# A change to a kernel

A Trainium2 kernel in raw Bass. Each change is traced through the code before it is run; then its result is given, and at the end why.

## The inputs

From the reference program:

~~~python
D_MODEL = 1024
BATCH = 1
SEQ = 256
DEPTH = 1
NSA_WIDTH = D_MODEL // 2
POOL_WIDTH = D_MODEL // 4
SGU_WIDTH = D_MODEL // 4
MIX_WIDTH = NSA_WIDTH + POOL_WIDTH + SGU_WIDTH
NSA_HEADS = 8
NSA_KV_GROUPS = 2
HEADS_PER_GROUP = NSA_HEADS // NSA_KV_GROUPS
HEAD_DIM = NSA_WIDTH // NSA_HEADS
KV_WIDTH = NSA_KV_GROUPS * HEAD_DIM
GATE_WIDTH = NSA_HEADS * 3
CMP_STRIDE = 16
CMP_LEN = 2 * CMP_STRIDE
CMP_HIDDEN = 2 * HEAD_DIM
SEL_BLOCK = 64
SEL_TOPK = 16
N_LOCAL_SEL = 2
SEL_RATIO = SEL_BLOCK // CMP_STRIDE
SEL_AGG = (1.0, 2.0, 2.0, 2.0, 1.0)
FORCE_SCORE = 1e9
WINDOW = 512
Q_BLOCK = 128
REL_BUCKETS = 32
REL_MAX_DIST = 1024
POOL_WINDOWS = (2, 4, 8, 16)
POOL_GROUPS = len(POOL_WINDOWS)
POOL_CH = POOL_WIDTH // POOL_GROUPS
SGU_GROUPS = 4
SGU_CH = SGU_WIDTH // SGU_GROUPS
SGU_CHUNK = 128
IN_WIDTHS = (NSA_WIDTH, KV_WIDTH, KV_WIDTH, KV_WIDTH, KV_WIDTH, KV_WIDTH, KV_WIDTH,
             GATE_WIDTH, POOL_WIDTH, SGU_WIDTH, SGU_WIDTH)
MEM_LEN = 256
def setup_inputs(seed=0):
    out = dict(first_inputs(seed))
    for name, value in second_inputs(seed + 1).items():
        if name != "x":
            out[name + "_2"] = value
    return out
def setup_inputs(seed=0):
    import zlib
    import numpy as np
    out = dict(_drawn_inputs(seed))
    spreads = {}
    factors = {'cmp_b1': 8.0,
     'cmp_b2': 8.0,
     'sgu_norm_b': 8.0,
     'conv_b': 6.794,
     'norm_mix_2': 5.807,
     'gdn_norm_2': 8.0,
     'dsa_q_norm_2': 8.0,
     'dsa_k_norm_2': 8.0,
     'conv_dw_b_2': 8.0,
     'conv_ln_g_2': 64.0,
     'conv_ln_b_2': 43.938,
     'norm_mem_2': 8.0,
     'norm_cross_2': 8.0,
     'xa_q_norm_2': 8.0,
     'xa_k_norm_2': 8.0,
     'norm_mlp_2': 15.185}
    for name, (base, spread) in spreads.items():
        noise = np.random.default_rng([zlib.crc32(name.encode()), seed]).standard_normal(out[name].shape)
        drawn = base * np.exp(spread * noise) if base else spread * noise
        out[name] = __import__('jax').numpy.asarray(drawn.astype(out[name].dtype))
    for name, factor in factors.items():
        out[name] = (out[name] * factor).astype(out[name].dtype)
    return out
~~~

## The kernel

This version passes the check below. Parts that the changes do not touch are left out, as marked.

~~~python
from contextlib import ExitStack
import numpy as np
import concourse.bass as bass
from concourse import mybir
F32 = mybir.dt.float32
F32R = mybir.dt.float32r
ALU = mybir.AluOpType
ACT = mybir.ActivationFunctionType
AX = mybir.AxisListType.X
P = 128
SEQ = 256
TT = SEQ // P
D = 1024
KD = D // P
EPS = 1e-6
MASKED = -1e30
LARGEST = 3.4e38
HEADS = 8
GROUPS = 2
HG = HEADS // GROUPS
HEAD_ORDER = tuple(g * HG + i for i in range(HG) for g in range(GROUPS))
DK = 64
CMP_STRIDE = 16
CMP_LEN = 32
NCMP = SEQ // CMP_STRIDE - 1
# ... lines 26 to 29 left out
POOL_WINDOWS = (2, 4, 8, 16)
REL_BUCKETS = 32
# ... lines 32 to 37 stand in the diff
DSA_HEADS = 4
DSA_TOPK = 64
# ... lines 40 to 45 left out
def t5_bucket(dist):
# ... lines 47 to 49 left out
    scale = np.float32(np.log(REL_MAX_DIST / exact))
# ... lines 51 to 53 left out
    at, out = 0, {}
# ... lines 55 to 58 left out
PAR, NPAR = columns([
# ... lines 60 to 62 left out
    ("conv_w", FFN_PAIRS * 6), ("conv_b", FFN_PAIRS * 2), ("gdn_conv", 48), ("a_log", 1), ("dt_bias", 1),
    ("gdn_norm", 1), ("w_qb", 512), ("w_qi", 512), ("w_kvb", 128), ("dq_norm", 1), ("dk_norm", 1),
    ("conv_dw", 2 * CONV_TAPS), ("dw_b", 2), ("ln_g", 2), ("ln_b", 2), ("xq_norm", 1), ("xk_norm", 1),
# ... lines 66 to 74 stand in the diff
EPS_VALUES = [EPS, 64 * EPS, P * EPS, 0, 0, 0, 0, 0]
GAIN = {n: i for i, n in enumerate(["mix", "memkv", "mem", "ffn", "mix2", "mem2", "cross", "mlp"])}
def shape_constants():
    c = np.zeros((P, NCON), np.float32)
    def put(name, a):
        lo, hi = CON[name]
        c[:a.shape[0], lo:hi] = a.reshape(a.shape[0], hi - lo)
    i = np.arange(P)
    row, col = i[:, None], i[None, :]
    same = row // CHUNK == col // CHUNK
    r64, c64 = row % CHUNK, np.arange(CHUNK)[None, :]
    put("ident", np.eye(P))
    put("neg_half", np.full((P, 8), -0.5))
# ... lines 88 to 104 stand in the diff
    counts = np.zeros((P, 2, SEQ), np.float32)
# ... lines 106 to 113 stand in the diff
    h = np.zeros((REL_BUCKETS + 1, DIST_COLS), np.float32)
    h[np.where(dist < 0, REL_BUCKETS, t5_bucket(dist)), np.arange(DIST_COLS)] = 1
# ... lines 116 to 137 left out
NORMED = [(n, t, half) for n in ("mix", "memkv", "mem", "mem2", "ffn", "mix2", "cross", "mlp") for t in range(TT)
# ... lines 139 to 141 left out
def plan():
    tiles = []
# ... lines 144 to 151 left out
    tiles.extend((n,) for n in ("q0", "q1", "bias_row", "kcvc", "kskw", "vsvw", "gates_parts", "pool", "gates", "u"))
# ... lines 153 to 156 left out
        tiles.extend(("cmp_s", t, g) for g in range(GROUPS))
# ... lines 158 to 173 left out
    tiles.extend((n,) for n in ("ug0", "ug1", "cq", "ck", "ab_parts", "dq", "dqi", "dk", "abw", "ab"))
# ... lines 175 to 184 left out
    tiles.extend((n, t) for n in ("gu", "gw") for t in range(TT))
# ... lines 186 to 194 left out
            tiles.extend(("row_all", "xk", i) for i in range(2))
# ... lines 196 to 215 left out
    for j in range(MLP_UNITS + MLP_LAG):
        if j < MLP_UNITS:
            units.append(("m1", j))
        if j >= MLP_LAG:
            units.append(("m2", j - MLP_LAG))
    fills = [("s", t, h) for t in range(TT) for h in HEAD_ORDER]
    pairs = ("o", "xq_sums", "ga", "row_d", "kA", "vA")
    for product in ("mv", "o", "out", "wo", "down", "il", "ga", "row_l", "row_d", "ln_mean", "kA", "dl", "vA", "dpT", "out2",
                    "xq_sums", "xwo", "m2"):
        fills += [(product, i) for i in range(1 if product == "ln_mean" else 2 if product in pairs else 4)]
    return tiles, units, fills
def block_kernel(nc, a, out):
    ctx = ExitStack()
    with ctx:
# ... lines 230 to 235 left out
        with nc.sbuf_tensor("x_normed", [P, TT, D], F32) as xn:
# ... lines 237 to 240 left out
        par = sb("par", [P, NPAR])
# ... lines 242 to 247 left out
        with nc.sbuf_tensor("arena", [P, ARENA], F32) as arena:
# ... lines 249 to 255 left out
        def parc(name):
            return par[:, PAR[name][0]:PAR[name][1]]
        def conc(name):
            return con[:, CON[name][0]:CON[name][1]]
        def cut(at, *shape):
            n = int(np.prod(shape))
            assert at + n <= ARENA
            v = arena[:, at:at + n]
            if len(shape) == 1:
                return v
            names = "abcd"[:len(shape)]
            return v.rearrange(f"p ({' '.join(names)}) -> p {' '.join(names)}", **dict(zip(names, shape)))
# ... lines 268 to 273 left out
        def eps_col(v):
            k = CON["eps"][0] + EPS_VALUES.index(v)
            return con[:, k:k + 1]
        ident = conc("ident")
        gains = parc("gains").rearrange("p (s k) -> p s k", k=KD)
        tiles, units, fills = plan()
# ... lines 280 to 282 left out
        tile_full = sem("tile_full")
        tile_read = [sem(f"tile_read{b}") for b in range(NB)]
        acc_full = sem("acc_full")
        acc_read = sem("acc_read")
        unit_loaded = [sem(f"unit_loaded{s}") for s in range(RING)]
        unit_spent = sem("unit_spent")
        def bank(name):
            return banks[TILE[name] % NB]
        def full(name):
            return tile_full, TILE[name] + 1
        def drained(name):
            return tile_read[TILE[name] % NB], TILE[name] // NB + 1
        def reader(name):
            return tile_read[TILE[name] % NB]
        def acc(name):
            return accs[FILL[name] % 4]
        def acc_filled(name):
            return acc_full, FILL[name] + 1
        def acc_drained(name):
            return acc_read, FILL[name] + 1
# ... lines 303 to 354 left out
        rstd_ready = sem("rstd_ready")
# ... lines 356 to 358 left out
        normed = sem("x_normed_ready")
# ... lines 360 to 402 left out
        softplus_ln = sem("softplus_ln_ready")
        decay_sum = sem("decay_summed")
        decay_exp = sem("decay_exps_ready")
        rows_ready = sem("gate_rows_ready")
# ... lines 407 to 424 left out
        qT = cut(0, 4, SEQ)
        toeplitz = cut(1024, HEADS, SEQ)
        pairs = cut(3072, 2, GROUPS, SEQ)
# ... lines 428 to 507 left out
        dsq = cut(2432, 2, SEQ)
        dsk = cut(2944, SEQ)
        w_idx = cut(3968, TT, 4)
        gate_parts = cut(15872, SEQ)
        ab_parts = cut(11840, SEQ)
# ... lines 513 to 527 left out
        gate_rows = cut(15424, 4, SEQ)
        row_tmp = cut(17472, 2, SEQ)
        gate_cols = cut(18496, TT, 4, GDN_HEADS)
# ... lines 531 to 536 stand in the diff
        xv = post_gain[:, :].rearrange("p (s n) -> p s n", s=TT)
        bke, kdec, bv, u_n, wT = [[cut(1024 * i + 512 * t, GDN_HEADS, P) for t in range(TT)] for i in range(5, 10)]
        pair_of = [cut(512 * t, GDN_HEADS, 2, CHUNK) for t in range(TT)]
        qkT = [cut(3200 + 256 * t, GDN_HEADS, CHUNK) for t in range(TT)]
        invT = [cut(2048 + 512 * t, GDN_HEADS, P) for t in range(TT)]
        gamma = [cut(9728 + 256 * t, GDN_HEADS, CHUNK) for t in range(TT)]
        step_s = [[cut(8192 + 512 * n + 256 * t, GDN_HEADS, CHUNK) for t in range(TT)] for n in range(2)]
        l2_sq = xn[:, :, :].rearrange("p t d -> p (t d)").rearrange("p (h t) -> p h t", h=8)
        oT = cut(2048, GDN_HEADS, SEQ)
        o_sq = cut(0, GDN_HEADS, SEQ)
# ... lines 547 to 554 left out
        low_half = [cut(2048 + 512 * i, 2, SEQ) for i in range(2)]
        relu2_s = [cut_split(16448 + 1024 * i, 2, 2, SEQ) for i in range(3)]
# ... lines 557 to 563 stand in the diff
            squared.remove(((post, 1), 0))
            squared.insert(squared.index(((stage, 0), 0)), ((post, 1), 0))
        SQUARED = {n: i + 1 for i, n in enumerate(squared)}
# ... lines 567 to 570 left out
        def stat(name, j=0):
            c = 2 * STATI[name] + j
            return stats[:, c:c + 1]
# ... lines 574 to 604 left out
        def cols(w, lo, n):
            return w[:, :, lo:lo + n]
        def rows(w, i, n=2):
            return w.rearrange("(k p) c -> p k c", p=P)[:, n * i:n * i + n, :]
        def source(u):
# ... lines 610 to 620 left out
            kind, i = u
# ... lines 622 to 644 left out
        def _(sp):
            def load(u):
# ... lines 647 to 650 left out
                shape, src = source(u)
# ... lines 652 to 676 left out
            def link(ins):
                chain[0] += 1
                ins.then_inc(pool_chain, 1)
                pool.wait_ge(pool_chain, chain[0])
# ... lines 681 to 774 left out
                pool.tensor_copy(pair_of[t][:, :, 1, :], conc("block_eye").unsqueeze(1).broadcast_to([P, GDN_HEADS, CHUNK])
                                 ).then_inc(first_eye, 1)
# ... lines 777 to 806 left out
        def _(act):
            chain = [0]
            def link(ins):
                chain[0] += 1
                ins.then_inc(act_chain, 1)
                act.wait_ge(act_chain, chain[0])
# ... lines 813 to 820 left out
            def drain(name, dst, src, func=ACT.Copy, **kw):
                act.wait_ge(*full(name))
                return act.activation(dst, src, func, **kw)
# ... lines 824 to 853 left out
            drain(("kcvc",), kcvcT, halves(("kcvc",))).then_inc(reader(("kcvc",)), 1)
            act.wait_ge(*full(("normT", "mix", 1, 1)))
            act.dma_start(xn[:, :, :], a["mem"].rearrange("(t p) d -> p t d", p=P)).then_inc(mem_in, 16)
            act.wait_ge(*drained(("kcvc",)))
            for g in range(GROUPS):
                src = kcvcT[DK * g:DK * g + DK]
                act.dma_start(pairs[0:DK, :, g, :], src).then_inc(shifted_in, 16)
                act.dma_start(pairs[DK:P, :, g, 0:SEQ - 1], src[:, :, 1:SEQ]).then_inc(shifted_in, 16)
            high_parts(upto("pool"))
            drain(("kskw",), keysT, halves(("kskw",))).then_inc(reader(("kskw",)), 1)
            high_parts(upto("u"))
            drain(("vsvw",), values.rearrange("p j t d -> p t j d"),
                  bank(("vsvw",))[:, :].rearrange("p (t j d) -> p t j d", t=TT, j=2)).then_inc(reader(("vsvw",)), 1)
            drain(("gates_parts",), gate_parts, bank(("gates_parts",))[:, 0:SEQ]).then_inc(reader(("gates_parts",)), 1)
            high_parts(upto("v"))
            drain(("gates",), gates.rearrange("p t h b -> p t (h b)"),
                  bank(("gates",))[:, 0:48].rearrange("p (t n) -> p t n", t=TT), ACT.Sigmoid).then_inc(reader(("gates",)), 1)
            act.wait_ge(mem_in, 16)
# ... lines 872 to 880 stand in the diff
                  ).then_inc(reader(("cmp_parts",)), 1)
            high_rows("memkv")
# ... lines 883 to 888 left out
            drain(("v",), v_g, halves(("v",)), ACT.Gelu_apprx_tanh).then_inc(reader(("v",)), 1)
            high_parts(upto(("mk", 1)))
            def head_exps(t, first, end):
                for n in range(first, end):
                    h = HEAD_ORDER[n]
                    act.wait_ge(first_max, HEADS * t + n + 1)
                    act.wait_ge(*acc_drained(("s", t, h)))
                    for j in range(2):
                        ins = act.activation(probs[t][h][:, j, :], probs[t][h][:, j, :], ACT.Exp, scale=-1.0,
                                             bias=soft[:, t, 0, h, j + 1:j + 2], accum_out=soft[:, t, 1, h, j + 1:j + 2])
# ... lines 899 to 974 left out
            for hp in range(2):
# ... lines 976 to 978 left out
                for t in range(TT):
                    act.wait_ge(neg_max, TT + 2 * hp + t + 1)
                    for j in range(2):
                        h = 2 * hp + j
                        ins = act.activation(mprobs[t][:, h, :], bank(("ms", t, hp))[:, SEQ * j:SEQ * j + SEQ], ACT.Exp,
                                             bias=msoft[:, t, 0, h:h + 1], accum_out=msoft[:, t, 1, h:h + 1])
# ... lines 985 to 1007 left out
            def last_tap(j):
                if j >= 3:
                    act.wait_ge(gated, j - 2)
                for g in range(2):
                    act.wait_ge(*drained(("up_half", j, g)))
                    ins = act.activation(conv[j % 3][:, g, :], up_sum[j % 2][:, g, :], ACT.Identity,
                                         scale=cw[:, j, g, 2:3], bias=cb[:, j, g:g + 1])
# ... lines 1015 to 1064 left out
            drain(("ck",), ckvT, bank(("ck",))[:, 0:SEQ])
            act.activation(kidxT, bank(("ck",))[:, SEQ:512], ACT.Copy).then_inc(reader(("ck",)), 1)
            high_parts(upto(("qkv", 1)))
            drain(("ab_parts",), ab_parts, bank(("ab_parts",))[:, 0:SEQ]).then_inc(reader(("ab_parts",)), 1)
            drain(("dq",), dqT, halves(("dq",))).then_inc(reader(("dq",)), 1)
            drain(("dqi",), dqiT, halves(("dqi",))).then_inc(reader(("dqi",)), 1)
            drain(("dk",), dkT, bank(("dk",))[:, 0:SEQ])
            act.activation(dv, bank(("dk",))[:, SEQ:SEQ + P].rearrange("p (t d) -> p t d", t=TT), ACT.Copy
# ... lines 1073 to 1087 stand in the diff
            for i in range(2):
                act.wait_ge(*drained(("xk", i)))
                act.activation(xk_sq[:, 2 * i:2 * i + 2, :], xkT[:, 2 * i:2 * i + 2, :], ACT.Square)
            gconv = parc("gdn_conv").rearrange("p (c w) -> p c w", w=4)
            def gdn_last_tap(i):
                name = ("qkv", i)
                act.wait_ge(*full(name))
                for c in range(2):
                    ins = act.activation(qkv[:, 2 * i + c, :], bank(name)[:, SEQ * c:SEQ * c + SEQ], ACT.Copy,
                                         scale=gconv[:, 2 * i + c, 3:4])
# ... lines 1098 to 1103 left out
            for t in range(TT):
                for par in range(2):
                    f = ("il", 2 * t + par)
                    n = P * (t + 1)
                    act.wait_ge(*acc_filled(f))
# ... lines 1109 to 1121 stand in the diff
                high_parts(upto(("qkv", i)) + 2)
                if i == 5:
# ... lines 1124 to 1126 left out
                if i == 1:
                    for n in range(2):
                        drain(("dr", n), exp_decay[:, 2 * n:2 * n + 2, :], halves(("dr", n)), ACT.Exp
                              ).then_inc(reader(("dr", n)), 1)
                    for t in range(TT):
                        f = ("ga", t)
                        act.wait_ge(*acc_filled(f))
                        act.activation(gamma[t], acc(f)[:, 0:SEQ].rearrange("p (h i) -> p h i", h=GDN_HEADS),
                                       ACT.Exp).then_inc(acc_read, 1)
                gdn_silu(i - 1)
                if i < 4:
                    joint_terms(*((27, 29), (29, 30), (30, CONV_TAPS))[i - 1])
                if i == 4:
                    act.wait_ge(silu_done, 4)
# ... lines 1141 to 1144 left out
            drain(("z", 0), zT[:, 0:2, :], halves(("z", 0)), ACT.Silu).then_inc(reader(("z", 0)), 1)
            drain(("z", 1), zT[:, 2:4, :], halves(("z", 1)), ACT.Silu).then_inc(reader(("z", 1)), 1)
            high_parts(upto(("out2", MIX_ORDER[0])))
            act.wait_ge(*acc_drained(("ln_mean", 0)))
            act.activation(conv_sq, conv_y, ACT.Square).then_inc(conv_sq_ready, 1)
            name = ("ln_var",)
            drain(name, conv_sq[:, 0, :], bank(name)[:, 0:SEQ], ACT.Sqrt, scale=1.0 / SEQ, bias=eps_col(EPS)
# ... lines 1152 to 1159 left out
            def sparse_exps(t):
                for par in range(2):
                    act.wait_ge(d_max, 2 * t + par + 1)
                    act.wait_ge(*acc_drained(("dl", 2 * t + par)))
                    for j in range(2):
                        h = 2 * j + par
                        ins = act.activation(dprobs[t][:, h, :], dprobs[t][:, h, :], ACT.Exp, scale=-1.0,
                                             bias=dsoft[:, t, 0, h:h + 1],
# ... lines 1168 to 1193 left out
            for c in range(2):
                ins = act.activation(mixT[:, 6 + c, :], conv_y[:, c, :], ACT.Silu, scale=parc("ln_g")[:, c:c + 1],
                                     bias=parc("ln_b")[:, c:c + 1])
# ... lines 1197 to 1272 left out
        def _(dve):
            chain = [0]
            def link(ins):
                chain[0] += 1
                ins.then_inc(dve_chain, 1)
                dve.wait_ge(dve_chain, chain[0])
# ... lines 1279 to 1288 left out
            def summed(name):
                dve.wait_ge(squares, SQUARED[name, 1])
                dve.scalar_tensor_tensor(out=stat(name), in0=stat(name), scalar=D * EPS, in1=stat(name, 1), op0=ALU.add,
                                         op1=ALU.add).then_inc(sums_ready, 1)
# ... lines 1293 to 1364 left out
            def score_heads(t, first, end):
                n = P * (t + 1)
                for h in HEAD_ORDER[first:end]:
# ... lines 1368 to 1375 left out
                    ins.then_inc(acc_read, 1)
            def compressed_scores(t):
                for g in range(GROUPS):
# ... lines 1379 to 1381 left out
                    dve.tensor_tensor(cmp_p[:, t, hs, 0:NCMP],
                                      bank(name)[:, 0:HG * NCMP].rearrange("p (h c) -> p h c", h=HG),
                                      cmp_bias[:, t, hs, :], ALU.add).then_inc(reader(name), 1)
                dve.wait_ge(*drained(("cmp_s", t, 0)))
                dve.wait_ge(*drained(("cmp_s", t, 1)))
                link(dve.tensor_reduce(soft[:, t, 0, :, 0], cmp_p[:, t, :, 0:NCMP], AX, ALU.max))
                link(dve.tensor_scalar(soft[:, t, 0, :, 0], soft[:, t, 0, :, 0], MASKED / 2, -1.0, ALU.max, ALU.mult))
                dve.tensor_tensor(cmp_p[:, t, :, 0:NCMP], cmp_p[:, t, :, 0:NCMP],
                                  soft[:, t, 0, :, 0:1].broadcast_to([P, HEADS, NCMP]), ALU.add).then_inc(neg_max, 1)
# ... lines 1391 to 1396 stand in the diff
                    low_rows("memkv", t, half)
            low_parts(upto(("mk", 0)))
            score_heads(1, 0, 4)
            for t in range(TT):
                dve.wait_ge(*drained(("v",)))
                link(dve.bn_stats(v_moments[:, t, :], v_g[:, t, :]))
                dve.bn_aggr(stats[:, 2 * STATI[("sgu", t)]:2 * STATI[("sgu", t)] + 2], v_moments[:, t, :]).then_inc(sgu_stat, 1)
# ... lines 1404 to 1604 left out
            def conv_taps(first, end):
                y = conv_y[:, 0, :]
                for w in range(first, end):
                    src = y_pad[:, 0, w:w + SEQ]
# ... lines 1609 to 1625 left out
            def gdn_taps(i):
                name = ("qkv", i)
                dve.wait_ge(tap3, i + 1)
                for s in (1, 2, 3):
                    for c in range(2):
                        o = qkv[:, 2 * i + c, s:SEQ]
                        ins = dve.scalar_tensor_tensor(out=o, in0=bank(name)[:, SEQ * c:SEQ * c + SEQ - s],
                                                       scalar=gconv[:, 2 * i + c, 3 - s:4 - s], in1=o, op0=ALU.mult,
                                                       op1=ALU.add)
# ... lines 1635 to 1654 stand in the diff
                            ).then_inc(reader(("cols",)), 1)
            low_parts(upto(("qkv", 3)))
            dve.wait_ge(*drained(("abw",)))
            for t in range(TT):
                for par in range(2):
                    dve.wait_ge(*acc_drained(("il", 2 * t + par)))
# ... lines 1661 to 1681 left out
            def row_inverse(tag):
                roots = ROOTS[tag][2]
# ... lines 1684 to 1719 left out
            dve.wait_ge(*acc_filled(f))
# ... lines 1721 to 1723 left out
            ins.then_inc(acc_read, 1)
# ... lines 1725 to 1731 left out
                return bank(name)[:, 0:SEQ].rearrange("p (h i) -> p h i", h=GDN_HEADS)
            for kind in ("kk", "qk"):
                for t in range(TT):
                    name = (kind, t)
                    dve.wait_ge(*full(name))
                    dve.wait_ge(*acc_drained(("ga", t)))
                    dve.tensor_tensor(pair_of[t][:, :, 0, :] if kind == "kk" else qkT[t], blocks_of(name), gamma[t], ALU.mult
                                      ).then_inc(reader(name), 1)
            topk_rounds(1, 2)
            def keys_by_token(t):
                f = ("kA", t)
                dve.wait_ge(*drained(("cols",)))
                dve.wait_ge(*acc_filled(f))
                dve.tensor_tensor(bke[t], acc_heads(f), col(t, 1), ALU.mult)
                dve.tensor_tensor(kdec[t], acc_heads(f), col(t, 2), ALU.mult).then_inc(acc_read, 1)
            def values_by_token(t):
                f = ("vA", t)
                dve.wait_ge(*acc_filled(f))
                dve.tensor_tensor(bv[t], acc_heads(f), col(t, 0), ALU.mult).then_inc(acc_read, 1)
            def conv_scaled():
                dve.wait_ge(*drained(("ln_var",)))
                link(dve.reciprocal(conv_sq[:, 0, :], conv_sq[:, 0, :]))
                dve.tensor_tensor(conv_y, conv_y, conv_sq[:, 0:1, :].broadcast_to([P, 2, SEQ]), ALU.mult).then_inc(conv_norm, 1)
# ... lines 1755 to 1787 left out
            signs = conc("signs").rearrange("p (l i) -> p l i", l=LEVELS)
# ... lines 1789 to 1880 left out
            scale_tile("cross", 0)
            turned_tile("cross", 0)
# ... lines 1883 to 1885 left out
            scale_tile("cross", 1)
            turned_tile("cross", 1)
# ... lines 1888 to 1891 left out
                dve.tensor_scalar(xq_root[:, hp], acc(("xq_sums", hp))[:, 0:4].rearrange("p (t j) -> p t j", t=TT),
                                  P * EPS, None, ALU.add).then_inc(acc_read, 1)
# ... lines 1894 to 1973 left out
        def _(pe):
            def open_tile(name):
                i = TILE[name]
                if i >= NB:
                    pe.wait_ge(tile_read[i % NB], i // NB)
                return banks[i % NB]
# ... lines 1980 to 2002 left out
            def summed(lo, n):
                return conc("sum_parts")[:, lo:lo + n]
# ... lines 2005 to 2185 left out
            def head_rows(h):
                return slice(DK * (h // HG), DK * (h // HG) + DK)
# ... lines 2188 to 2214 left out
            def compress_out():
# ... lines 2216 to 2221 left out
                for j in range(4):
                    for g in range(GROUPS):
                        ins = pe.matmul(ps[32 * j:32 * j + NCMP, 64 + DK * g:64 + DK * g + DK],
                                        cmp_hT[:, 1, NCMP * g:NCMP * g + NCMP], w2[:, 1, :], start=True, stop=True)
# ... lines 2226 to 2237 stand in the diff
                        score_pair(0, i)
            def within_v(step):
# ... lines 2240 to 2455 left out
            ins.then_inc(tile_full, 1)
# ... lines 2457 to 2467 stand in the diff
                pe.wait_ge(acc_read, FILL[f] - 3)
                return acc(f)
            pe.wait_ge(*drained(("dqi",)))
            for t in range(TT):
                for par in range(2):
# ... lines 2473 to 2478 left out
                    ins.then_inc(acc_full, 1)
            split_pair(("qkv", 1), "mix2")
            def pick_row(p, n=P):
# ... lines 2482 to 2516 stand in the diff
            def sum_rows(ps, row, group, squared, start=False, stop=False):
                return pe.matmul(ps[32 * group:32 * group + 32, 0:SEQ], row, squared, start=start, stop=stop)
            def row_col(i):
# ... lines 2520 to 2550 stand in the diff
            for c in range(2):
                ins = pe.matmul(ps[:, 0:SEQ], conc("ones"), conv_y[:, c, :], start=(c == 0), stop=(c == 1))
            ins.then_inc(acc_full, 1)
            qT2, kT2, vT2 = qkv[:, 0:4, :], qkv[:, 4:8, :], qkv[:, 8:12, :]
            pe.wait_ge(*acc_drained(("row_l", 3)))
# ... lines 2556 to 2579 left out
            def sparse_probs(t):
                pe.wait_ge(d_weighed, t + 1)
                for par in range(2):
# ... lines 2583 to 2587 left out
                    ins.then_inc(acc_full, 1)
            def sparse_mixed():
                ps = open_tile(("do",))
                pe.wait_ge(*acc_drained(("dpT", 3)))
# ... lines 2592 to 2597 left out
            def four(name, lhs, rhs):
                ps = open_tile(name)
# ... lines 2600 to 2605 stand in the diff
            key_products("qk", qT2)
            by_token("kA", kT2)
# ... lines 2608 to 2670 left out
            for n in range(NCHUNK):
# ... lines 2672 to 2694 left out
                if n:
                    for h in range(GDN_HEADS):
                        pe.matmul(ps[:, CHUNK * h:CHUNK * h + CHUNK], state[(n - 1) % 2][:, h, :],
                                  qeT[:, h, CHUNK * n:CHUNK * n + CHUNK], start=(h == 0), stop=False)
                for h in range(GDN_HEADS):
                    ins = pe.matmul(ps[:, CHUNK * h:CHUNK * h + CHUNK], v_new[r, h, :], qkT[t][r, h, :],
# ... lines 2701 to 2725 stand in the diff
                             lambda n, p, kk, t: act_s["out2"][p][:, 2 * pair[n] + kk, P * t:P * t + P],
                             lambda n: low_there(("mix", "out2", pair[n])), lambda: rows_T("cross", 0))
# ... lines 2728 to 2733 left out
                    ins = token_tile_of_pair(ps, "cross", ("xq", 0), t, c)
            ins.then_inc(tile_full, 1)
            rows_split("cross")
            def cross_sums(hp):
# ... lines 2738 to 2743 left out
                ins.then_inc(acc_full, 1)
# ... lines 2745 to 2848 left out
    both = {}
# ... lines 2850 to 2912 left out
~~~

## The check

Each version is built for the chip and then run in the instruction-level simulator with its race detector on. The run must end, and the outputs must be finite and agree with the reference within bounds. A version can fail by a data race, a semaphore race, a deadlock, NaN or inf, wrong values, a read of memory that it has not written, or a refusal by the build. The simulator fills memory that was never written with NaN and refuses most reads of bytes that still belong to an earlier tile.

## Change 1, to the kernel above

~~~diff
--- before.py
+++ after.py
@@ -32,6 +32,7 @@
 REL_MAX_DIST = 1024
 DIST_COLS = 2 * SEQ
 GDN_HEADS = 4
+GATES = 64
 CHUNK = 64
 NCHUNK = SEQ // CHUNK
 LEVELS = 6
@@ -66,9 +67,9 @@
 ])
 CON, NCON = columns([
     ("ident", 128), ("neg_half", 8), ("eps", 8), ("root_scale", 1), ("root_bias", 1), ("pick_col", 64),
-    ("signs", LEVELS * CHUNK), ("block_eye", CHUNK), ("later", CHUNK), ("neg_pick", 4), ("half_col", 32), ("block_ones", 128),
+    ("signs", LEVELS * CHUNK), ("block_eye", CHUNK), ("later", CHUNK), ("neg_pick", 4), ("half_col", 34), ("block_ones", 128),
     ("ones", 128), ("inv_count", 512), ("chunk_keep", SEQ),
-    ("sum_parts", 32),
+    ("sum_parts", 40),
 ])
 CON_FIRST = CON["root_bias"][1]
 PAR_FIRST = PAR["gains"][1]
@@ -88,17 +89,19 @@
     put("eps", np.tile(np.array(EPS_VALUES, np.float32), (P, 1)))
     c[:, CON["pick_col"][0] + 32] = 1
     kind, group = i % 32, i // 32
-    sparse = (kind == 3) | (kind == 4)
-    put("root_scale", np.where(kind == 0, P, np.where(kind == 2, 1 / P, np.where(sparse & (group == 2), 1 / 64, 1)))[:, None])
-    put("root_bias", np.where(kind == 0, P * EPS, np.where(sparse & (group < 2), 64 * EPS, EPS))[:, None])
-    put("half_col", (np.arange(32)[None, :] == 3 + row // 64).astype(np.float32))
+    queries = (kind < 2) & (group < 2)
+    cross = ((kind == 2) | (kind == 7)) & (group % 2 == 1)
+    sparse = (kind > 2) & (kind < 7)
+    put("root_scale", np.where(queries, P, np.where(cross, 1 / P, np.where(sparse & (group == 2), 1 / 64, 1)))[:, None])
+    put("root_bias", np.where(queries, P * EPS, np.where(sparse & (group == 0), 64 * EPS, EPS))[:, None])
+    put("half_col", (np.arange(34)[None, :] == 5 + row // 64).astype(np.float32))
     put("signs", np.stack([
         (r64 == c64).astype(np.float32)
         - ((r64 // (2 * n) == c64 // (2 * n)) & (r64 % (2 * n) >= n) & (c64 % (2 * n) < n))
         for n in (2 ** level for level in range(LEVELS))], 1))
     put("block_eye", (r64 == c64).astype(np.float32))
     put("later", np.where(c64 >= r64, 0, MASKED))
-    put("neg_pick", -(row == np.arange(4)[None, :]).astype(np.float32))
+    put("neg_pick", -(row % 32 == np.arange(4)[None, :]).astype(np.float32))
     put("block_ones", same.astype(np.float32))
     put("ones", np.ones((P, P)))
     t = np.arange(SEQ)
@@ -106,8 +109,8 @@
     for g, w in enumerate(POOL_WINDOWS):
         counts[64 * (g % 2):64 * (g % 2) + 64, g // 2] = np.float32(1) / np.minimum(t + 1, w).astype(np.float32)
     put("inv_count", counts)
-    put("chunk_keep", np.tile((t % CHUNK != 0).astype(np.float32), (4, 1)))
-    put("sum_parts", np.tile(np.eye(32), (4, 1)))
+    put("chunk_keep", np.tile((t % CHUNK != 0).astype(np.float32), (GATES, 1)))
+    put("sum_parts", np.tile(np.eye(32), (4, 2))[:, 0:40])
     return c
 def bucket_one_hots():
     dist = np.arange(DIST_COLS) - (SEQ - 1)
@@ -531,6 +534,8 @@
         state = [cut(at, GDN_HEADS, P) for at in (18528, 512)]
         v_new = cut(19040, GDN_HEADS, P)
         a_rate = cut(19552, 1)
+        gate_par = cut(19554, 2)
+        head_params = par[0:4, PAR["a_log"][0]:PAR["dt_bias"][1]]
         kbT = cut(20480, GDN_HEADS, SEQ)
         qeT = cut(21504, GDN_HEADS, SEQ)
         exp_decay = hT[:, 0:GDN_HEADS, :]
@@ -557,7 +562,7 @@
         xk_sq = mixT[:, 0:4, :]
         root_rows = cut(17984, 2, SEQ)
         ROOTS = {"all": (conc("root_scale"), conc("root_bias"), root_rows[:, 0, :]),
-                 "o": (1.0 / P, eps_col(EPS), root_rows[:, 1, :])}
+                 "o": (1.0 / P, eps_col(EPS)[0:64], root_rows[0:64, 1, :])}
         STATI = {n: i for i, n in enumerate(STATS)}
         squared = [(n, j) for n in STATS if n[0] != "sgu" for j in range(2 if n in SUMMED else 1)]
         for post, stage in BY_TILE[:3]:
@@ -872,9 +877,8 @@
             for t in range(TT):
                 square(("memkv", t), xn[:, t, :])
             drain(("pool",), pool_a[:, :, 16:272], halves(("pool",))).then_inc(reader(("pool",)), 1)
-            for t in range(TT):
-                act.wait_ge(rstd_ready, STATI[("memkv", t)] + 1)
-                act.activation(xn[:, t, :], xn[:, t, :], ACT.Copy, scale=stat(("memkv", t))).then_inc(normed, 1)
+            act.wait_ge(rstd_ready, STATI[("memkv", 0)] + 1)
+            act.activation(xn[:, 0, :], xn[:, 0, :], ACT.Copy, scale=stat(("memkv", 0))).then_inc(normed, 1)
             drain(("u",), uT, halves(("u",)), ACT.Gelu_apprx_tanh).then_inc(reader(("u",)), 1)
             high_parts(upto(("mk", 0)))
             drain(("cmp_parts",), cmp_parts, bank(("cmp_parts",))[:, 0:2 * P].rearrange("p (v d) -> p v d", v=2)
@@ -1073,15 +1077,17 @@
                            ).then_inc(reader(("dk",)), 1)
             name = ("abw",)
             drain(name, w_idx, bank(name)[:, 0:8].rearrange("p (t n) -> p t n", t=TT), ACT.Copy, scale=1.0 / 16
-                  ).then_inc(reader(name), 1)
+                  )
+            act.activation(gate_par[0:GATES, :], bank(name)[0:GATES, 8:10], ACT.Copy).then_inc(reader(name), 1)
             act.wait_ge(rows_cleared, 1)
-            drain(("ab",), row_tmp[0:4, 0, :], bank(("ab",))[0:4, 0:SEQ], ACT.Identity, bias=parc("dt_bias")[0:4, :])
-            act.activation(gate_rows[0:4, 0, :], bank(("ab",))[0:4, SEQ:512], ACT.Sigmoid).then_inc(reader(("ab",)), 1)
+            act.wait_ge(*drained(name))
+            drain(("ab",), row_tmp[0:GATES, 0, :], bank(("ab",))[0:GATES, 0:SEQ], ACT.Identity, bias=gate_par[0:GATES, 1:2])
+            act.activation(gate_rows[0:GATES, 0, :], bank(("ab",))[0:GATES, SEQ:512], ACT.Sigmoid).then_inc(reader(("ab",)), 1)
             act.wait_ge(*drained(("ab",)))
-            link(act.activation(row_tmp[0:4, 1, :], row_tmp[0:4, 0, :], ACT.Abs))
-            link(act.activation(row_tmp[0:4, 1, :], row_tmp[0:4, 1, :], ACT.Exp, scale=-1.0))
-            act.activation(a_rate[0:4, :], parc("a_log")[0:4, :], ACT.Exp)
-            act.activation(row_tmp[0:4, 1, :], row_tmp[0:4, 1, :], ACT.Ln, bias=1.0).then_inc(softplus_ln, 1)
+            link(act.activation(row_tmp[0:GATES, 1, :], row_tmp[0:GATES, 0, :], ACT.Abs))
+            link(act.activation(row_tmp[0:GATES, 1, :], row_tmp[0:GATES, 1, :], ACT.Exp, scale=-1.0))
+            act.activation(a_rate[0:GATES, :], gate_par[0:GATES, 0:1], ACT.Exp)
+            act.activation(row_tmp[0:GATES, 1, :], row_tmp[0:GATES, 1, :], ACT.Ln, bias=1.0).then_inc(softplus_ln, 1)
             act.wait_ge(*drained(("dk",)))
             act.activation(dsq, dqT, ACT.Square)
             act.activation(dsk, dkT, ACT.Square)
@@ -1109,13 +1115,13 @@
                     act.activation(relu_l[t][par], acc(f)[:, 0:2 * n].rearrange("p (j s) -> p j s", j=2), ACT.Relu
                                    ).then_inc(acc_read, 1)
             act.wait_ge(decay_sum, 1)
-            link(act.activation(row_tmp[0:4, 0, :], gate_rows[0:4, 3, :], ACT.Exp))
-            act.activation(gate_rows[0:4, 2, :], gate_rows[0:4, 2, :], ACT.Exp).then_inc(decay_exp, 1)
+            link(act.activation(row_tmp[0:GATES, 0, :], gate_rows[0:GATES, 3, :], ACT.Exp))
+            act.activation(gate_rows[0:GATES, 2, :], gate_rows[0:GATES, 2, :], ACT.Exp).then_inc(decay_exp, 1)
             joint_terms(25, 27)
             def row_root(tag):
                 scale, bias, roots = ROOTS[tag]
                 name = ("row_sum", tag)
-                drain(name, roots, bank(name)[:, 0:SEQ], ACT.Sqrt, scale=scale, bias=bias).then_inc(reader(name), 1)
+                drain(name, roots, bank(name)[0:roots.shape[0], 0:SEQ], ACT.Sqrt, scale=scale, bias=bias).then_inc(reader(name), 1)
             for i in range(1, 6):
                 if i == 1:
                     gdn_last_tap(1)
@@ -1391,6 +1397,9 @@
             score_heads(0, 0, 4)
             low_parts(upto("v"))
             score_heads(0, 4, HEADS)
+            dve.wait_ge(rstd_ready, STATI[("memkv", 1)] + 1)
+            dve.wait_ge(normed, NORMED.index(("memkv", 0, 0)) + 1)
+            dve.tensor_scalar(xn[:, 1, :], xn[:, 1, :], stat(("memkv", 1)), None, ALU.mult).then_inc(normed, 1)
             drain_norm("memkv")
             for t in range(TT):
                 for half in range(2):
@@ -1635,20 +1644,20 @@
                     if s < 3:
                         link(ins)
                 ins.then_inc(reader(name), 1)
-            u_row, ln_row = row_tmp[0:4, 0, :], row_tmp[0:4, 1, :]
-            dec, last_less = gate_rows[0:4, 3, :], gate_rows[0:4, 2, :]
+            u_row, ln_row = row_tmp[0:GATES, 0, :], row_tmp[0:GATES, 1, :]
+            dec, last_less = gate_rows[0:GATES, 3, :], gate_rows[0:GATES, 2, :]
             dve.wait_ge(softplus_ln, 1)
             link(dve.scalar_tensor_tensor(out=ln_row, in0=u_row, scalar=0.0, in1=ln_row, op0=ALU.max, op1=ALU.add))
-            link(dve.tensor_scalar(ln_row, ln_row, a_rate[0:4, :], -1.0, ALU.mult, ALU.mult))
-            link(dve.tensor_tensor_scan(dec, conc("chunk_keep")[0:4, :], ln_row, 0.0, ALU.mult, ALU.add))
+            link(dve.tensor_scalar(ln_row, ln_row, a_rate[0:GATES, :], -1.0, ALU.mult, ALU.mult))
+            link(dve.tensor_tensor_scan(dec, conc("chunk_keep")[0:GATES, :], ln_row, 0.0, ALU.mult, ALU.add))
             def by_chunk(v):
                 return v.rearrange("p (n i) -> p n i", n=NCHUNK)
-            dve.tensor_tensor(by_chunk(last_less), by_chunk(dec)[:, :, CHUNK - 1:CHUNK].broadcast_to([4, NCHUNK, CHUNK]),
+            dve.tensor_tensor(by_chunk(last_less), by_chunk(dec)[:, :, CHUNK - 1:CHUNK].broadcast_to([GATES, NCHUNK, CHUNK]),
                               by_chunk(dec), ALU.subtract).then_inc(decay_sum, 1)
             gdn_taps(0)
             low_parts(upto(("qkv", 2)))
             dve.wait_ge(decay_exp, 1)
-            dve.tensor_tensor(gate_rows[0:4, 1, :], gate_rows[0:4, 0, :], u_row, ALU.mult).then_inc(rows_ready, 1)
+            dve.tensor_tensor(gate_rows[0:GATES, 1, :], gate_rows[0:GATES, 0, :], u_row, ALU.mult).then_inc(rows_ready, 1)
             gdn_taps(1)
             dve.wait_ge(*full(("cols",)))
             dve.tensor_copy(gate_cols, bank(("cols",))[:, 0:32].rearrange("p (t k h) -> p t k h", t=TT, k=4)
@@ -2226,12 +2235,13 @@
                 ins.then_inc(tile_full, 1)
             def compressed_heads(t):
                 pe.wait_ge(*drained(("cmp_kv",)))
-                for g in range(GROUPS):
-                    ps = open_tile(("cmp_s", t, g))
-                    for i in range(HG):
-                        ins = pe.matmul(ps[:, NCMP * i:NCMP * i + NCMP], qT[head_rows(HG * g), i, P * t:P * t + P],
+                tiles_of = [open_tile(("cmp_s", t, g)) for g in range(GROUPS)]
+                for i in range(HG):
+                    for g in range(GROUPS):
+                        ins = pe.matmul(tiles_of[g][:, NCMP * i:NCMP * i + NCMP], qT[head_rows(HG * g), i, P * t:P * t + P],
                                         cmp_kT[head_rows(HG * g), :], start=True, stop=True)
-                    ins.then_inc(tile_full, 1)
+                        if i == HG - 1:
+                            ins.then_inc(tile_full, 1)
             def within_u(step):
                 if step == 11:
                     for i in range(2, 4):
@@ -2457,11 +2467,16 @@
             pe.wait_ge(*drained(("ab_parts",)))
             ps = open_tile(("abw",))
             for t in range(TT):
-                ins = pe.matmul(ps[:, 4 * t:4 * t + 4], ab_parts[:, P * t:P * t + P], summed(8, 4), start=True, stop=True)
+                pe.matmul(ps[:, 4 * t:4 * t + 4], ab_parts[:, P * t:P * t + P], summed(8, 4), start=True, stop=True)
+            for g in range(2):
+                ins = pe.matmul(ps[32 * g:32 * g + 32, 8:10], ident[0:4, 2 * g:2 * g + 32],
+                                head_params, start=True, stop=True)
             ins.then_inc(tile_full, 1)
             ps = open_tile(("ab",))
             for n in range(2):
-                ins = pe.matmul(ps[0:4, SEQ * n:SEQ * n + SEQ], summed(4 * n, 4), ab_parts, start=True, stop=True)
+                for g in range(2):
+                    ins = pe.matmul(ps[32 * g:32 * g + 32, SEQ * n:SEQ * n + SEQ], summed(4 * n + 2 * g, 32), ab_parts,
+                                    start=True, stop=True)
             ins.then_inc(tile_full, 1)
             split_pair(("qkv", 0), "mix2")
             def open_acc(f):
@@ -2482,35 +2497,48 @@
                 return ident[:, p:p + 1].broadcast_to([P, n])
             def in_chunk(half):
                 return slice(CHUNK * half, CHUNK * half + CHUNK)
+            def group_rows(g):
+                return slice(32 * g, 32 * g + 32)
+            def pick_in_group(g, r, n=P):
+                return ident[group_rows(g), 32 * g + r:32 * g + r + 1].broadcast_to([32, n])
             def gate_row(tag, kind):
-                for i in range(2):
-                    ps = open_tile((tag, i))
+                tiles_of = [open_tile((tag, i)) for i in range(2)]
+                for j in range(2):
+                    for i in range(2):
+                        ins = pe.matmul(tiles_of[i][:, SEQ * j:SEQ * j + SEQ], pick_in_group(i, j), gate_rows[group_rows(i), kind, :],
+                                        start=True, stop=True)
+                        if j:
+                            ins.then_inc(tile_full, 1)
+            def decay_differences():
+                tiles_of = [open_acc(("ga", t)) for t in range(TT)]
+                for ps in tiles_of:
+                    pe.matmul(ps[:, 0:SEQ].rearrange("p (h i) -> p h i", h=GDN_HEADS), ident,
+                              conc("later").unsqueeze(1).broadcast_to([P, GDN_HEADS, CHUNK]), start=True, stop=False)
+                for turn in range(2):
                     for j in range(2):
-                        ins = pe.matmul(ps[:, SEQ * j:SEQ * j + SEQ], pick_row(2 * i + j), gate_rows[:, kind, :],
-                                        start=True, stop=True)
-                    ins.then_inc(tile_full, 1)
-            def decay_differences(t):
-                ps = open_acc(("ga", t))
-                pe.matmul(ps[:, 0:SEQ].rearrange("p (h i) -> p h i", h=GDN_HEADS), ident,
-                          conc("later").unsqueeze(1).broadcast_to([P, GDN_HEADS, CHUNK]), start=True, stop=False)
-                for h in range(GDN_HEADS):
-                    for half in range(2):
-                        dec = gate_rows[:, 3, P * t + CHUNK * half:P * t + CHUNK * half + CHUNK]
-                        o = ps[in_chunk(half), CHUNK * h:CHUNK * h + CHUNK]
-                        pe.matmul(o, pick_row(h, CHUNK), dec, start=False, stop=False)
-                        ins = pe.matmul(o, dec, conc("neg_pick")[:, h:h + 1].broadcast_to([P, CHUNK]), start=False,
-                                        stop=(h == GDN_HEADS - 1))
-                ins.then_inc(acc_full, 1)
+                        for half in range(2):
+                            for t in range(TT):
+                                g = (t + turn) % 2
+                                h = 2 * g + j
+                                at = P * t + CHUNK * half
+                                dec = gate_rows[group_rows(g), 3, at:at + CHUNK]
+                                o = tiles_of[t][in_chunk(half), CHUNK * h:CHUNK * h + CHUNK]
+                                pe.matmul(o, pick_in_group(g, j, CHUNK), dec, start=False, stop=False)
+                                ins = pe.matmul(o, dec, conc("neg_pick")[group_rows(g), j:j + 1].broadcast_to([32, CHUNK]),
+                                                start=False, stop=(turn == 1 and j == 1))
+                                if turn == 1 and j == 1 and half == 1:
+                                    ins.then_inc(acc_full, 1)
             pe.wait_ge(decay_sum, 1)
             gate_row("dr", 3)
-            for t in range(TT):
-                decay_differences(t)
+            decay_differences()
             pe.wait_ge(rows_ready, 1)
             ps = open_tile(("cols",))
+            heads_at = ident[0:GATES, 0:GATES].rearrange("p (g c) -> p g c", g=2)[:, :, 0:2]
             for t in range(TT):
                 for kind in range(4):
                     at = 16 * t + 4 * kind
-                    ins = pe.transpose(ps[:, at:at + 4], gate_rows[0:4, kind, P * t:P * t + P], ident[0:4, 0:4])
+                    ins = pe.transpose(ps[:, at:at + 4].rearrange("p (g c) -> p g c", g=2), gate_rows[0:GATES, kind, P * t:P * t + P],
+                                       heads_at)
             ins.then_inc(tile_full, 1)
             for i in range(2, 6):
                 split_pair(("qkv", i), "mix2")
@@ -2520,31 +2548,35 @@
                 return conc("pick_col")[:, 32 - i:64 - i]
             pe.wait_ge(row_squares, 1)
             ps = open_tile(("row_sum", "all"))
-            for i, squared in enumerate((l2_sq[:, 0:4, :], l2_sq[:, 4:8, :])):
-                for q in range(4):
-                    sum_rows(ps, row_col(i), q, squared[:, q, :], start=(i == 0))
-            for q, squared in enumerate((dsq[:, 0, :], dsq[:, 1, :], dsk)):
-                sum_rows(ps, conc("half_col"), q, squared)
-            for q in range(4):
-                ins = sum_rows(ps, row_col(2), q, xk_sq[:, q, :], stop=True)
-            ins.then_inc(tile_full, 1)
+            half_col = conc("half_col")
+            for j in range(2):
+                for g in range(4):
+                    sum_rows(ps, row_col(j), g, l2_sq[:, 2 * g + j, :], start=(j == 0))
+            sum_rows(ps, half_col[:, 2:34], 0, dsq[:, 0, :])
+            sum_rows(ps, row_col(2), 1, xk_sq[:, 0, :])
+            sum_rows(ps, half_col[:, 2:34], 2, dsk, stop=True)
+            sum_rows(ps, row_col(2), 3, xk_sq[:, 2, :])
+            sum_rows(ps, half_col[:, 0:32], 0, dsq[:, 1, :], stop=True)
+            sum_rows(ps, row_col(7), 1, xk_sq[:, 1, :], stop=True)
+            sum_rows(ps, row_col(7), 3, xk_sq[:, 3, :], stop=True).then_inc(tile_full, 1)
             split_pair(("z", 0), "mix2")
             pe.wait_ge(row_roots["all"], 1)
             roots = ROOTS["all"][2]
-            for i in range(4):
-                ps = open_acc(("row_l", i))
-                for j in range(2):
-                    h = 2 * i + j
-                    ins = pe.matmul(ps[:, SEQ * j:SEQ * j + SEQ], pick_row(32 * (h % 4) + h // 4), roots, start=True, stop=True)
-                ins.then_inc(acc_full, 1)
-            for i, groups in enumerate(((0, 1), (2,))):
-                ps = open_acc(("row_d", i))
-                for n, q in enumerate(groups):
-                    for half in range(2):
-                        ins = pe.matmul(ps[in_chunk(half), SEQ * n:SEQ * n + SEQ], pick_row(32 * q + 3 + half, CHUNK), roots,
-                                        start=True, stop=True)
-                ins.then_inc(acc_full, 1)
+            tiles_of = [open_acc(("row_l", i)) for i in range(4)]
+            for j in range(2):
+                for i in range(4):
+                    ins = pe.matmul(tiles_of[i][:, SEQ * j:SEQ * j + SEQ], pick_in_group(i, j), roots[group_rows(i), :],
+                                    start=True, stop=True)
+                    if j:
+                        ins.then_inc(acc_full, 1)
             gate_row("br", 0)
+            tiles_of = [open_acc(("row_d", i)) for i in range(2)]
+            for i, n, half in ((0, 0, 0), (1, 0, 0), (0, 0, 1), (0, 1, 0), (0, 1, 1), (1, 0, 1)):
+                g = 2 * i
+                ins = pe.matmul(tiles_of[i][in_chunk(half), SEQ * n:SEQ * n + SEQ], pick_in_group(g, 3 + 2 * n + half, CHUNK),
+                                roots[group_rows(g), :], start=True, stop=True)
+                if half and n == 1 - i:
+                    ins.then_inc(acc_full, 1)
             split_pair(("z", 1), "mix2")
             pe.wait_ge(conv_joint, CONV_TAPS - SINGLE_TAPS)
             ps = open_acc(("ln_mean", 0))
@@ -2600,6 +2632,14 @@
                 for h in range(GDN_HEADS):
                     ins = pe.matmul(ps[:, P * h:P * h + P], lhs(h), rhs(h), start=True, stop=True)
                 ins.then_inc(tile_full, 1)
+            def broadcast_rows(name, groups, rows, src):
+                tiles_of = [open_tile((*name, i)) for i in range(2)]
+                for j in range(2):
+                    for i, g in enumerate(groups):
+                        ins = pe.matmul(tiles_of[i][:, SEQ * j:SEQ * j + SEQ], pick_in_group(g, rows[j]), src[group_rows(g), :],
+                                        start=True, stop=True)
+                        if j:
+                            ins.then_inc(tile_full, 1)
             for i in range(2):
                 pe.wait_ge(*drained(("br", i)))
             key_products("kk", kbT)
@@ -2701,25 +2741,17 @@
                                     start=(n == 0 and h == 0), stop=(h == GDN_HEADS - 1))
                 ins.then_inc(tile_full, 1)
                 if n == 2:
-                    for i in range(2):
-                        ps = open_tile(("row_all", "xk", i))
-                        for j in range(2):
-                            ins = pe.matmul(ps[:, SEQ * j:SEQ * j + SEQ], pick_row(32 * (2 * i + j) + 2), roots,
-                                            start=True, stop=True)
-                        ins.then_inc(tile_full, 1)
+                    broadcast_rows(("row_all", "xk"), (1, 3), (2, 7), roots)
             out2_part(2)
             pe.wait_ge(row_squares, 2)
             ps = open_tile(("row_sum", "o"))
-            for q in range(4):
-                ins = sum_rows(ps, row_col(0), q, o_sq[:, q, :], start=True, stop=True)
+            for j in range(2):
+                for g in range(2):
+                    ins = sum_rows(ps, row_col(j), g, o_sq[:, 2 * g + j, :], start=(j == 0), stop=(j == 1))
             ins.then_inc(tile_full, 1)
             out2_part(4)
             pe.wait_ge(row_roots["o"], 1)
-            for i in range(2):
-                ps = open_tile(("row_all", "o", i))
-                for j in range(2):
-                    ins = pe.matmul(ps[:, SEQ * j:SEQ * j + SEQ], pick_row(32 * (2 * i + j)), ROOTS["o"][2], start=True, stop=True)
-                ins.then_inc(tile_full, 1)
+            broadcast_rows(("row_all", "o"), (0, 1), (0, 1), ROOTS["o"][2])
             out2_part(len(out2_steps))
             pair = MIX_ORDER[2:]
             split_last_units([("out2", c) for c in pair], False,
~~~

### Trace

1. Hunks in order.
- Constants: `GATES = 64`; `half_col` 32→34, `sum_parts` 32→40; `root_scale`, `root_bias`, `neg_pick`, `chunk_keep` refilled.
- Buffers: `gate_par` at arena 19554..19556, `head_params` in `par`; `ROOTS["o"]` cut to 64 partitions.
- ACT/DVE: memkv tile 1 scaling moves from ACT to DVE, with `normed`.
- ACT: `abw` gains columns 8:10; gate rows grow from 4 to 64 partitions; `row_root` slices by `roots.shape[0]`.
- DVE: gate arithmetic on 64 rows.
- PE: `compressed_heads` interleaved; `abw`, `ab`, `gate_row`, `decay_differences`, `cols`, `row_sum`, `row_l`, `row_d`, `row_all` use 32-row groups; `row_d` moves behind `gate_row("br", 0)`.

2. `root_scale`/`root_bias` against the sums. `l2_sq[:, 2 * g + j, :]` goes to group g, row j: q heads 0..3 in groups 0,1; k heads in groups 2,3. `queries` gives P and P·EPS exactly there. `half_col[:, 2:34]` has a one where m+2 = 5+half, so rows 3,4; `half_col[:, 0:32]` gives rows 5,6. Thus dsq0 and dsq1 fill rows 3..6 of group 0 (scale 1, bias 64·EPS), dsk rows 3,4 of group 2 (1/64, EPS). xk is in rows 2 and 7 of groups 1 and 3 (1/P, EPS). These match the old formulas. Unused rows sum to zero and get a positive bias, so the root stays nonzero. Slice `row_col(7)` is 25:57 of 64 columns, in range.

3. Accumulation in `row_sum all`: is a group restarted? `start=(j == 0)` opens each quadrant once. All later writes lack start; stops fall on dsq1, xk1, dsk and xk3, each the last in its quadrant. The Trainium skill's PSUM page puts the zero region at bank × written quadrants, so four 32-partition groups do not clear each other. The "o" version opens quadrants 0 and 1 at j=0 and closes at j=1; only `[0:64]` is drained, with bias `eps_col(EPS)[0:64]`.

4. Reads of roots. `row_l`: tile i picks group i, rows 0,1, giving h=2i+j. `row_d` trips: (0,0,0)→row 3, (1,0,0)→group 2 row 3, (0,0,1)→4, (0,1,0)→5, (0,1,1)→6 with increment, (1,0,1)→4 with increment. Exactly two `acc_full` increments, in fill order. xk: groups 1,3, rows 2,7. All agree with step 2.

5. `abw`. For g=0, `ident[0:4, 0:32]` puts heads 0..3 on rows 0..3; for g=1, `ident[0:4, 2:34]` puts heads 2,3 on rows 32,33; every other row is a written zero. `head_params` has a_log and dt_bias, two adjacent columns. Columns 8:10 are disjoint from 0:8 and nothing accumulates, so a second start is harmless. Has PE seen the rest of `par`? `w_qb` is in `par` and the earlier tile dq is evidently made from it; the wait itself is in left-out lines. On ACT, `gate_par` is written with the increment, then `act.wait_ge(*drained(name))` precedes its use as bias.

6. `ab`. Slices are summed(0), (2), (4), (6), each 32 wide; the last ends at column 38 of 40. Column c selects p%32 = c%32. Group 0 rows 0,1 are heads 0,1; group 1 rows 0,1 are heads 2,3. Do other rows carry NaN? They are sums of `ab_parts` rows, all of which the old K=128 product already consumed, so they were finite. Their rate is exp(0)=1, the scan is non-positive, and `last_less` is at most 0 before Exp, so nothing overflows.

7. Gate chain. `chunk_keep` now fills 64 rows; `a_rate`, `row_tmp`, and all four kinds of `gate_rows` are written on 0:64 before use. The clear of `gate_rows` is still ahead by `rows_cleared`. Rows 64:128 are no longer read. `gate_par` lies after `a_rate` (19552..19553) and below `kbT` at 20480; no printed buffer covers it, though some cuts are left out.

8. Row tiles: the Trainium skill states that different row tiles writing one bank × quadrant together collide. `gate_row`, `row_l`, `row_d` and `broadcast_rows` give each row group its own bank. `compressed_heads` gives rows 0:64 and 64:128 separate tiles, with increments g=0 then g=1.

9. `decay_differences` is harder: bank t gets group t in turn 0 and group 1−t in turn 1. At the change, the order is g0→bank0 high (two), g1→bank1 high (two), g1→bank0 low. The g1 write to bank0 begins only after two equally long g1 products, which themselves started after the g0 pair. Next, g0→bank1 low follows two further g1 products that come after g1→bank1 high. So a bank never has both groups in flight. The `later` product uses all rows and opens the accumulation; every further product has start=False. Increments are at turn 1, j=1, half=1, first t=0, then t=1. Signs: `neg_pick` with row%32 picks row j of either group.

10. `cols`. `heads_at` is [64,2,2], columns 0,1,32,33 of ident; output `[128,2,2]` gives heads 0,1,2,3. In the mathematics `in.T @ identity` this selects the right rows, and both counts are 4. Would the builder demand a square identity? The Trainium skill gives only `out = in.T @ identity`; it does not say a square is required. This stays a residual risk.

11. memkv on DVE. The ACT squares wait on `mem_in`; `rstd_ready` follows them, so the DMA and the square's read of `xn[:, 1, :]` precede the write. `dve.wait_ge(normed, NORMED.index(("memkv", 0, 0)) + 1)` places DVE's increment after ACT's, so the counter has one order. Could DVE wait on PE work that itself needs tile 1? DVE waits first for scores 4..8, made at `within_u` step 11, before v. The following `drain_norm("memkv")` already required memkv products at this place. Exact PE placement of those transposes is left out.

12. Moved `row_d`. Fill order is row_l, row_d, ln_mean, as PE still writes it. Opening four `row_l` accumulators needs only both `ga` fills drained, and ACT does that without needing row_l. The br tiles now come ahead of row_d; whether their slots are drained by work that waits for row_d depends on left-out lines, and no printed line shows a cycle.

13. Weighing: indices, constants, flags and increments close on printed lines. The riskiest new access is the two-group write in `decay_differences`, closed by the `for t in range(TT)` interleave with `g = (t + turn) % 2`. Behind it are the non-square transpose operand and the br/row_d order. The forecast is that the version should pass; a build refusal at the transpose is the leading alternative.

Verdict before the run: it passes the check (chance of passing: 71 in 100).

### Result

The version failed with a data race.

~~~text
PsumBankConflict: PSUM bank conflict (core 0): PE WRITE(acc2) and the earlier PE WRITE(acc2) both use PSUM bank 6, partitions 0-31, and nothing orders them: the earlier instruction is PE instruction #2831 and engine PE is only synchronized with PE instructions through #2763. PSUM collision: two Tensor Engine matmuls from different row tiles (stationary operands at SBUF partitions 0 and 32, tiling mode 32x64) write the same PSUM bank quadrant (partitions 0-63 and 0-63) without ordering. The PE array runs different row tiles of one tiling mode concurrently; on trn2 this is NRT error 1004 (PSUM_COLLISION) at 4 or more fp32 columns per matmul and silently wrong sums at 1-2 columns.
Prior Instruction I-6800 :  PE Matmult out=[dt.float32@acc2_set+64:[[512, 64], [1, 64]]] in=[dt.float32@con_set+723:[[1824, 32], [0, 64]], dt.float32@arena_set+16192:[[26624, 32], [1, 64]]] start_tensor_calc=False stop_tensor_calc=False tile_size=(32, 64) tile_position=(0, 0) 
Current Instruction I-6807 :  PE Matmult out=[dt.float32@acc2_set+128:[[512, 64], [1, 64]]] in=[dt.float32@arena_set+868160:[[26624, 32], [1, 64]], dt.float32@con_set+58400:[[1824, 32], [0, 64]]] start_tensor_calc=False stop_tensor_calc=False tile_size=(32, 64) tile_position=(32, 0) 
~~~

## Trying a fix

The message pairs two products of `decay_differences` in acc2, bank 6. I-6800 is turn 0, t=0, j=1, half=0: its stationary `dec` is group 0 (position (0, 0)), its output column 64, h=1. I-6807 is turn 1, t=0, j=0, half=0: its stationary pick is group 1 (position (32, 0)), column 128, h=2. Both write partitions 0-63. Six products lie between, and none carries a semaphore that PE waits on; PE is synchronized only through #2763, before #2831. The line `g = (t + turn) % 2` brings this about, and bank t=1 has the same swap. A repair must make PE wait for completion of turn 0. One increment on its last product covers both banks, since matmuls complete in order. The other printed row-group loops keep one group per bank.

~~~diff
--- before.py
+++ after.py
@@ -408,4 +408,5 @@
         decay_exp = sem("decay_exps_ready")
         rows_ready = sem("gate_rows_ready")
+        decay_turned = sem("decay_groups_turned")
         rows_cleared = sem("row_tiles_cleared")
         kb_ready = sem("kb_ready")
@@ -2529,4 +2530,7 @@
                                 if turn == 1 and j == 1 and half == 1:
                                     ins.then_inc(acc_full, 1)
+                    if turn == 0:
+                        ins.then_inc(decay_turned, 1)
+                        pe.wait_ge(decay_turned, 1)
             pe.wait_ge(decay_sum, 1)
             gate_row("dr", 3)
~~~

The added test would sit once after turn 0, so every group-0 product in bank t=0 and group-1 product in bank t=1 is complete before the groups swap. The last turn-0 product carries no other increment, and its wait needs nothing from another engine, so no cycle arises. One more semaphore must fit the total, which rests on left-out lines. The non-square transpose and the moved `row_d` run later and could still hide a fault. Chance of passing: 80 in 100.

The patched version stopped with an error in the simulator.

~~~text
ValueError: I-6826: in transpose mode, the moving operand (rhs / identity) has 4 elements per partition, fewer than its 64 partitions. The simulator supports that only with bfloat16 data and 128 partitions in it and in out, the one case measured on a chip; otherwise give it as many elements per partition as partitions
~~~

### A second try, on top of the first

The run no longer reports the acc2 conflict: I-6807 is passed, so the first fault is gone, and another that it hid shows at I-6826. The change turned the `cols` call from `gate_rows[0:4, ...]` with `ident[0:4, 0:4]` into `gate_rows[0:GATES, ...]` with `heads_at`. That operand spans 64 partitions but holds 2 times 2, so 4, elements in each. Transpose mode wants as many elements as partitions; the data is float32, so the bfloat16 case named does not apply. The repair must select columns 0, 1, 32, 33 of `ident` outside transpose mode. An ordinary matmul does: it computes `lhsT.T @ rhs` with the same two operands and output. Widening `heads_at` to 64 columns would also change the output layout and its drain. No other printed transpose takes this operand.

~~~diff
--- before.py
+++ after.py
@@ -2542,6 +2542,6 @@
                 for kind in range(4):
                     at = 16 * t + 4 * kind
-                    ins = pe.transpose(ps[:, at:at + 4].rearrange("p (g c) -> p g c", g=2), gate_rows[0:GATES, kind, P * t:P * t + P],
-                                       heads_at)
+                    ins = pe.matmul(ps[:, at:at + 4].rearrange("p (g c) -> p g c", g=2), gate_rows[0:GATES, kind, P * t:P * t + P],
+                                    heads_at, start=True, stop=True)
             ins.then_inc(tile_full, 1)
             for i in range(2, 6):
~~~

Each of the eight products contracts 64 partitions into four disjoint columns of the 32 drained; all start at partition 0, so they share one row tile, and nothing accumulates between them. The new risk is that a product, unlike a transpose, multiplies the unpicked rows by zero, so those must be finite, as step 6 holds. The one `tile_full` increment stays on the last product. Later hunks, the moved `row_d` among them, have not yet run under this check. Chance of passing: 80 in 100.

The patched version passed the check.

The run confirms both repairs together: the ordering between the turns and the `cols` matmul, whose outputs stay in bounds. The wait cures the bank fault, though it also holds each bank for the other's last turn-0 product. The patched version was not run on a chip. The second patch gives up transpose mode only. Neither repair was the only one open, although the tries say "must": the two groups could have had separate banks, or the selector could have been widened, each with a changed drain. The moved `row_d` and the DVE scaling passed with the whole, but no run tested either alone.

## Why change 1 failed

The rule that decides the case is in the Trainium skill's PSUM page and in the message: different row tiles must not write one bank quadrant at the same time, and software must synchronize them. Before the change, `pick_row` and the full-height `gate_rows[:, 3, ...]` made every product of `decay_differences` contract all 128 partitions, so a bank never met two row tiles.

The second fault has its rule from the simulator's message: in transpose mode the moving operand needs as many elements per partition as it has partitions, outside one bfloat16 case. The message states what the simulator supports; it does not show what a chip would do with this operand. The old `ident[0:4, 0:4]` met it with 4 and 4. An ordinary product with the same selector is not bound by it.

On a chip, overlapping writes 64 columns wide would raise error 1004. Whether two products this far apart would overlap is not run and not settled by the skill pages.

The trace in hindsight. Step 9 went wrong. It reached the exact place, gave the order correctly, and concluded: "So a bank never has both groups in flight." That rested on "two equally long g1 products" running in step with the group 0 pair, which is a timing estimate. Step 8 had already cited the rule, and the PSUM page adds that software must ensure synchronization between such writes. Step 13 then called the interleave the line that closes the risk, though it only spaces the writes. Step 6 has a slip that caused no fault: rows 2 and 3 of group 0 hold heads 2 and 3, as step 5 says, so their rate is the exponential of `a_log` and not exp(0)=1.

The second suspicion, the non-square transpose operand in step 10, was right, but the trace expected a build refusal. The build accepted it, and the simulator refused it once the first fault was gone. The patched version keeps `heads_at` and uses it in an ordinary matmul. The br/`row_d` order of step 12 is unaltered in the patched version, and it passed.

To carry over. When a TensorE product is split into 32-row groups, list for each PSUM bank and quadrant which stationary start partitions write it. Two different row tiles of one tiling mode there need separate banks, or a wait or an explicit drain between them, since other matmuls placed between are not an ordering. When a transpose's identity is cut to a few columns, compare its elements per partition with its partitions.
